# A change to a kernel

A Trainium2 kernel in raw Bass. Each change is traced through the code before it is run; then its result is given, and at the end why.

## The inputs

From the reference program:

~~~python
D_MODEL = 1024
BATCH = 1
SEQ = 256
DEPTH = 2
GRID_W = 64
CTX_LEN = 256
N_MIXERS = 4
EPS = 1e-6
ROPE_THETA = 10000.0
Q_BLOCK = 128
FNET_GROUPS = 8
FNET_GROUP_DIM = D_MODEL // FNET_GROUPS
DIFF_HEAD_DIM = 64
DIFF_HEADS = D_MODEL // (2 * DIFF_HEAD_DIM)
HGRN_EXPAND = 128
HGRN_HEADS = D_MODEL // HGRN_EXPAND
HGRN_HEAD_V = D_MODEL // HGRN_HEADS
HGRN_FORGET_DIM = HGRN_HEADS * HGRN_EXPAND
HGRN_CHUNK = 64
GQA_HEAD_DIM = 128
GQA_Q_HEADS = D_MODEL // GQA_HEAD_DIM
GQA_KV_HEADS = 2
GQA_GROUP = GQA_Q_HEADS // GQA_KV_HEADS
D_FF = -(-8 * D_MODEL // (3 * 256)) * 256
N_FNET_LAYERS = len(range(0, DEPTH, N_MIXERS))
N_DIFF_LAYERS = len(range(1, DEPTH, N_MIXERS))
N_HGRN_LAYERS = len(range(2, DEPTH, N_MIXERS))
N_GQA_LAYERS = len(range(3, DEPTH, N_MIXERS))
DEPTH_2 = 1
N_META = 16
MLA_HEADS = 8
MLA_NOPE = 128
MLA_ROPE = 64
MLA_V = 128
MLA_Q_RANK = 256
MLA_KV_RANK = 256
MLA_WIDTH = MLA_HEADS * MLA_V
ROPE_BASE = 10000.0
NA_HEADS = 16
NA_HEAD_DIM = 64
def setup_inputs(seed=0):
    out = dict(first_inputs(seed))
    for name, value in second_inputs(seed + 1).items():
        if name != "x":
            out[name + "_2"] = value
    return out
def setup_inputs(seed=0):
    import zlib
    import numpy as np
    out = dict(_drawn_inputs(seed))
    spreads = {}
    factors = {'fnet_b_out': 7.473,
     'diff_q_gain': 8.0,
     'diff_k_gain': 8.0,
     'diff_lambda': 2.975,
     'diff_subln_gain': 5.308,
     'norm_w_2': 5.962,
     'q_lat_norm_w_2': 8.0,
     'kv_lat_norm_w_2': 8.0,
     'mla_qn_w_2': 8.0,
     'mla_qpe_w_2': 8.0,
     'mla_kn_w_2': 8.0,
     'mla_kpe_w_2': 8.0,
     'na_q_norm_w_2': 8.0,
     'na_k_norm_w_2': 8.0,
     'na_meta_bias_2': 3.872}
    for name, (base, spread) in spreads.items():
        noise = np.random.default_rng([zlib.crc32(name.encode()), seed]).standard_normal(out[name].shape)
        drawn = base * np.exp(spread * noise) if base else spread * noise
        out[name] = jnp.asarray(drawn.astype(out[name].dtype))
    for name, factor in factors.items():
        out[name] = (out[name] * factor).astype(out[name].dtype)
    return out
~~~

## The kernel

This version passes the check below. Parts that the changes do not touch are left out, as marked.

~~~python
import math
from contextlib import ExitStack
import numpy as np
import concourse.bass as bass
from concourse import mybir
F32 = mybir.dt.float32
F32R = mybir.dt.float32r
ACT = mybir.ActivationFunctionType
ALU = mybir.AluOpType
AX_X = mybir.AxisListType.X
P = 128
D = 1024
KD = D // P
L = 256
# ... lines 15 to 19 left out
D_FF = 2816
KF = D_FF // P
# ... lines 22 to 24 left out
N_META = 16
L2 = L + N_META
# ... lines 27 to 31 left out
SPLIT_SLOTS = 4
AHEAD = SPLIT_SLOTS
SLAB = 2048
HALF = SLAB // 2
# ... lines 36 to 45 left out
KEYS_W = 2 * NEAR + 2 * N_META
def shape_tables():
# ... lines 48 to 54 left out
    norm = 1.0 / math.sqrt(L * P)
# ... lines 56 to 85 left out
KEPT = sum(list(TABLE_COLS.values())[:N_KEPT])
FOURIER = 2 * P + L
SPAN = 30 + 32
PAR_ROWS = {"norm_gain": 4 * KD, "fnet_b": KD, "norm_w": KD, "q_lat": 2, "kv_lat": 2, "subln": 1, "dq": 1,
            "dk": 1, "qn": 1, "kn": 1, "qpe": 1, "kpe": 1, "naq": 1, "nak": 1, "lam_a": 1, "lam_b": 1,
            "c": KD, "c_ctx": KD}
PAR_AT = {}
for _name, _n in PAR_ROWS.items():
    PAR_AT[_name] = sum(PAR_ROWS[x] for x in list(PAR_ROWS)[:list(PAR_ROWS).index(_name)])
N_PAR = sum(PAR_ROWS.values())
N_ADA = 2 * 6 * KD
# ... lines 97 to 101 left out
    at, out = 0, {}
# ... lines 103 to 107 left out
G = slab_starts()
# ... lines 109 to 124 left out
        ADA_SLABS.append(dict(group=_g, p=_i // 2, half=_i % 2, slot=_slot,
                              use=sum(x["slot"] == _slot for x in ADA_SLABS)))
# ... lines 127 to 132 left out
def build(nc, d, out):
    with ExitStack() as ctx:
        def sb(name, shape, dt=F32):
            return ctx.enter_context(nc.sbuf_tensor(name, shape, dt))
        def sem(name):
            return ctx.enter_context(nc.semaphore(name))
        ps = ctx.enter_context(nc.psum_tensor("ps", [P, 8, 512], F32))
        x_lat = sb("x_lat", [P, KD, L])
        x_ctx = sb("x_ctx", [P, KD, LC])
        x_meta = sb("x_meta", [P, KD, N_META])
        HW = L2 + L
        hh = sb("hh", [P, KD, HW], F32R)
        hl = sb("hl", [P, KD, HW], F32R)
# ... lines 146 to 148 left out
        wh = sb("wh", [P, SPLIT_SLOTS, HALF], F32R)
        wl = sb("wl", [P, SPLIT_SLOTS, HALF], F32R)
        big = sb("big", [P, 13824])
        tab = sb("tab", [P, KEPT])
        ex = sb("ex", [P, 2, 2, 512])
        sq = sb("sq", [P, 2, HW])
        rstd = sb("rstd", [P, 2, HW])
        nrm = sb("nrm", [P, 2, HW])
        t1 = sb("t1", [P, L2])
        rows = big[:, 12000:12000 + 2 * P]
        par = sb("par", [P, N_ADA + N_PAR])
        ada = sb("ada", [P, 2, 6 * KD, 2])
# ... lines 161 to 168 left out
        flat_ex = ex[:].rearrange("p a b c -> p (a b c)")
        gsc = sb("gsc", [P, 2, 2, KD, 2])
# ... lines 171 to 173 left out
        sml = sb("sml", [P, 16])
# ... lines 175 to 182 left out
        T, at = {}, 0
# ... lines 184 to 186 left out
        def view(at, n, pattern=None, **kw):
# ... lines 188 to 232 left out
        bias = view(6400 + 8 * KEYS_W, 4 * KEYS_W, "p (s n) -> p s n", s=4)
# ... lines 234 to 257 left out
        def par_of(name, k=0, n=1):
            at = N_ADA + PAR_AT[name] + k
            return par[:, at:at + n]
# ... lines 261 to 277 left out
        split = sem("half_split")
        used = sem("half_used")
# ... lines 280 to 295 left out
        s_sum = sem("norm_summed")
        s_added = sem("norm_squares_added")
        s_rstd = sem("norm_rstd")
        s_mul = sem("norm_scaled")
        s_hh = sem("norm_rounded")
# ... lines 301 to 307 stand in the diff
        s_f1s = sem("fnet_inner_scaled")
        s_f2 = sem("fnet_outer")
        s_f2a = sem("fnet_rounded")
        s_f2v = sem("fnet_split")
        s_opa = sem("outproj_biased")
        s_x = sem("x_updated")
        s_silu = sem("gate_silu")
        s_fin = sem("ffn_tile_complete")
        s_act = sem("act_written")
        s_ar = sem("act_rounded")
        s_as = sem("act_split")
        s_unit = sem("unit_done")
# ... lines 320 to 388 left out
        def round_half(act, q, at):
            act.wait_ge(landed[at // 2 % RAW_SLOTS], 2 * (q - at) + 16 * (at // 2 // RAW_SLOTS + 1))
            positive(act, used, q - SPLIT_SLOTS + 1)
            for v, place in half_parts(at):
                ins = nc.scalar.activation(place(wh), v, ACT.Copy)
            ins.then_inc(rounded, 1)
        def split_low(dve, q, at):
            dve.wait_ge(rounded, q + 1)
            for v, place in half_parts(at):
                ins = nc.vector.tensor_tensor(place(wl), v, place(wh).bitcast(F32), ALU.subtract)
            ins.then_inc(split, 1)
        def load_slab(sp, g, at, src, k, n):
# ... lines 401 to 404 left out
            sp.dma_start(raw[:, at % RAW_SLOTS, 0:k * n].rearrange("p (k n) -> p k n", k=k),
                         src.rearrange("(k p) n -> p k n", p=P)).then_inc(landed[at % RAW_SLOTS], 16)
        def tile_of(which, at, k, n):
            return which[:, at % SPLIT_SLOTS, 0:k * n].rearrange("p (k n) -> p k n", k=k)
        def product(o, w_hi, w_lo, m_hi, m_lo, first, last, **kw):
            nc.tensor.matmul(o, w_hi, m_hi, start=first, stop=False, **kw)
            nc.tensor.matmul(o, w_hi, m_lo, start=False, stop=False, **kw)
            return nc.tensor.matmul(o, w_lo, m_hi, start=False, stop=last, **kw)
        def round_next(act, q, n=1):
            for h in range(q, q + n):
                if h + AHEAD < 2 * G["end"]:
                    round_half(act, h + AHEAD, h + AHEAD)
        def split_next(dve, q, n=1):
            for h in range(q, q + n):
                if h + AHEAD < 2 * G["end"]:
                    split_low(dve, h + AHEAD, h + AHEAD)
        def mod_parts(layer, n, ctx_too):
            sec = 0 if n == 0 else 3
            parts = [(lambda k: x_lat[:, k, :], 0, L, lambda k: gsc[:, layer, n, k, 0:1],
                      lambda k: ada[:, layer, sec * KD + k, 0:1])]
            if ctx_too:
                parts.append((lambda k: x_ctx[:, k, :], L, LC, lambda k: gsc[:, layer, n, k, 1:2],
                              lambda k: ada[:, layer, sec * KD + k, 1:2]))
# ... lines 428 to 443 stand in the diff
            "ffn1": (KD, D, mod_parts(1, 1, False), hh, hl),
            "second": (KD, D, [(lambda k: x_lat[:, k, :], 0, L, lambda k: par_of("norm_w", k), None),
                               (meta_of, L, N_META, lambda k: par_of("norm_w", k), None)],
                       hh, hl),
            "lat": (2, MLA_RANK, [(lambda k: lat32[:, k, 0:L], 0, L, lambda k: par_of("q_lat", k), None),
# ... lines 449 to 451 left out
        BASE, SPLIT_BASE, at = {}, {}, 0
# ... lines 453 to 457 left out
        ORDER = list(NORMS)
        SUMS = {"ffn0": [(5, 0, NT)], "diff": [(0, 0, NT)], "ffn1": [(7, 0, L)],
# ... lines 460 to 465 left out
        def norm_square(act, name, k):
            _, _, parts, _, _ = NORMS[name]
            b = BASE[name]
            if name in X_OF:
                act.wait_ge(s_x, X_OF[name] + k + 1)
            if name in GATHERED and k >= 2:
                act.wait_ge(s_added, added_before(name, max(k - 2, 1)))
            elif k >= 2:
                act.wait_ge(s_sum, b + k - 1)
            at = 0
            for src, _, w, _, _ in parts:
                ins = nc.scalar.activation(sq[:, k % 2, at:at + w], src(k), ACT.Square)
                at += w
            ins.then_inc(s_sq, 1)
        def norm_rstd(act, link, name):
            tiles, dim, parts, _, _ = NORMS[name]
            n = sum(p[2] for p in parts)
            act.wait_ge(s_sum, BASE[name] + tiles)
            for bank, a, b in SUMS[name]:
                ins = nc.scalar.activation(rstd[:, 1, a:b], ps[:, bank, 0:b - a], ACT.Ln, bias=eps_c[:, 0:1],
# ... lines 486 to 495 stand in the diff
                act.wait_ge(s_mul, BASE[name] + k + 1)
                at = 0
                for src, off, w, _, shift in parts:
                    ins = nc.scalar.activation(hi[:, k, off:off + w], norm_place(src, k, at, w), ACT.Identity,
                                               bias=shift(k) if shift else 0.0)
                    at += w
                ins.then_inc(s_hh, 1)
        def norm_act(act, link, name):
            for k in range(NORMS[name][0]):
                norm_square(act, name, k)
            norm_rstd(act, link, name)
            if NORMS[name][3] is not None:
# ... lines 508 to 513 stand in the diff
            def scaled(k):
                if k >= 2:
                    dve.wait_ge(s_h, b + k - 1)
                at = 0
                for src, _, w, scale, _ in parts:
                    ins = nc.vector.scalar_tensor_tensor(out=norm_place(src, k, at, w), in0=src(k),
                                                         scalar=scale(k), in1=rstd[:, 0, at:at + w],
                                                         op0=ALU.mult, op1=ALU.mult)
                    at += w
                ins.then_inc(s_mul, 1)
            def shifted(k):
                dve.wait_ge(s_mul, b + k + 1)
                if hi is not None:
                    dve.wait_ge(s_hh, sb_ + k + 1)
                at = 0
                for part, off, w, _, shift in parts:
                    src = norm_place(part, k, at, w)
                    if hi is None:
                        ins = nc.vector.tensor_scalar(h32[:, k, off:off + w], src, shift(k), None, ALU.add)
                    else:
                        ins = nc.vector.scalar_tensor_tensor(
                            out=lo[:, k, off:off + w], in0=src, scalar=shift(k) if shift else 0.0,
                            in1=hi[:, k, off:off + w].bitcast(F32), op0=ALU.add, op1=ALU.subtract)
                    at += w
                ins.then_inc(s_h, 1)
            scaled(0)
            for k in range(tiles):
                if between:
                    between(k)
                if k + 1 < tiles:
                    scaled(k + 1)
                shifted(k)
        def squares_added(pool, name):
            n = sum(p[2] for p in NORMS[name][2])
            for k in range(1, N_ADDED):
                pool.wait_ge(s_sq, BASE[name] + k + 1)
# ... lines 550 to 554 left out
                nc.gpsimd.tensor_tensor(sq_acc[:, 0:n], first, sq[:, k % 2, 0:n], ALU.add).then_inc(s_added, 1)
        def norm_sum(pe, name, k):
            tiles, _, parts, _, _ = NORMS[name]
            if name in GATHERED and k < N_ADDED:
                if k == N_ADDED - 1:
                    pe.wait_ge(s_added, added_before(name, k))
                    bank, a, b = SUMS[name][0]
                    nc.tensor.matmul(ps[:, bank, 0:b - a], T["ones"], sq_acc[:, a:b], start=True, stop=False)\
                        .then_inc(s_sum, N_ADDED)
                return
            pe.wait_ge(s_sq, BASE[name] + k + 1)
            for bank, a, b in SUMS[name]:
                ins = nc.tensor.matmul(ps[:, bank, 0:b - a], T["ones"], sq[:, k % 2, a:b], start=(k == 0),
                                       stop=(k == tiles - 1))
            ins.then_inc(s_sum, 1)
# ... lines 570 to 572 left out
        def unit(kind, q, k, col, cols, width, frees, **kw):
            return dict(kind=kind, q=q, k=k, col=col, cols=cols, w=width, frees=frees, **kw)
        def seg(dst, a, b):
            return (dst, a, b)
        DIFF_UNITS, LAT_UNITS, GATE_UNITS, MLA_UNITS, NA_GATE_UNITS, NA_UNITS = [], [], [], [], [], []
# ... lines 578 to 581 left out
        for s in range(4):
            for h in (2 * s, 2 * s + 1):
                DIFF_UNITS.append(unit("head", 2 * DQ_G[s] + h % 2, KD, 0, P, L, 1,
                                       red="half", dim=64, gain="dq", rope=("cos_d", "sin_d", L), out=[],
                                       dst=dq[:, h, :]))
            for t in range(4):
# ... lines 588 to 594 stand in the diff
        LAT_UNITS.append(unit("head", 2 * G["kpe"] + 1, KD, 0, P, L2, 2, red="half", dim=64,
                              gain="kpe", rope=("cos_m", "sin_m", L2), out=[],
                              dst=[(slice(0, 64), slice(0, L2), kp[0:64, :]),
                                   (slice(64, P), slice(0, L), kp[64:P, N_META:L2]),
                                   (slice(64, P), slice(L, L2), kp[64:P, 0:N_META])]))
        KPE = LAT_UNITS[-1]
# ... lines 601 to 607 left out
        def key_value_units(h2):
            q = 2 * UKV_G[h2 // 2] + h2 % 2
            keys = [unit("head", q, 2, j * 256, P, L2, 0, red="ones", dim=128, gain="kn", rope=None,
                         out=[seg(kn[:, 2 * h2 + j, :], 0, L2)] if j == 0 else
                         [seg(kn[:, 2 * h2 + j, 0:N_META], L, L2), seg(kn[:, 2 * h2 + j, N_META:L2], 0, L)],
                         src=L) for j in range(2)]
# ... lines 614 to 622 left out
        for s in range(4):
            second, third = na_v[s][1:]
# ... lines 625 to 644 left out
        for u, bank in zip(na_v[3], (6, 5, 6)):
# ... lines 646 to 683 left out
        def unit_out(u):
            bank = u["bank"]
# ... lines 686 to 688 left out
        def unit_done(eng, u):
            if u["frees"]:
                eng.wait_ge(used, u["q"] + 1)
            else:
                eng.wait_ge(s_unit, u["mid"])
# ... lines 694 to 713 left out
                ins = nc.tensor.matmul(ps[32 * (k % 4):32 * (k % 4) + N_META, u["bank"], 0:256], x_meta[:, k, :],
                                       raw[:, q // 2 % RAW_SLOTS, k * 256:(k + 1) * 256], start=(k < 4), stop=(k >= 4))
# ... lines 716 to 753 left out
        def unit_sum(pe, u):
            h, m = u["h"], u["cols"]
            pe.wait_ge(s_usq, h + 1)
            positive(pe, s_urs, h - 1)
            nc.tensor.matmul(ps[0:m, 3 + h % 2, 0:u["w"]], T[u["red"]][0:m, 0:m],
                             square_of(u), start=True, stop=True).then_inc(s_usum, 1)
# ... lines 760 to 763 left out
        def unit_inverse(act, link, u):
            m, w = u["cols"], u["w"]
            act.wait_ge(s_usum, u["h"] + 1)
            positive(act, s_unrm, u["h"] - 1)
            inverse = inverse_of(u)
            link(nc.scalar.activation(inverse, ps[0:m, 3 + u["h"] % 2, 0:w], ACT.Ln,
                                      bias=eps_c[0:m, 0:1], scale=1.0 / u["dim"]))
            nc.scalar.activation(inverse, inverse, ACT.Exp, scale=-0.5).then_inc(s_urs, 1)
# ... lines 772 to 794 left out
        def units_act(act, link, phase, halves=True):
            lag = phase[0]["lag"]
            for i in range(len(phase) + lag):
                if i < len(phase):
                    u = phase[i]
                    if u["kind"] == "head":
                        unit_square(act, u)
                    else:
                        unit_done(act, u)
                    if u["kind"] not in ("head", "meta", "latent"):
                        f = ACT.Silu if u["kind"] == "silu" else ACT.Copy
                        if type(u["dst"]) is list:
                            for c, place in enumerate(u["dst"]):
                                ins = nc.scalar.activation(place, unit_out(u)[:, c * P:(c + 1) * P], f)
                        else:
                            ins = nc.scalar.activation(u["dst"], unit_out(u), f)
                        ins.then_inc(s_ucp, 1)
                if i >= lag and phase[i - lag]["kind"] == "head":
                    unit_inverse(act, link, phase[i - lag])
                for q in halves_after(phase, i) if halves else ():
                    round_next(act, q)
        def meta_summed(dve, link, u):
            unit_done(dve, u)
            part = [ps[32 * j:32 * j + N_META, u["bank"], 0:256] for j in range(4)]
# ... lines 819 to 824 left out
        def units_dve(dve, link, mark, phase, halves=True):
# ... lines 826 to 864 left out
            done = [u for u in phase if u.get("rope")]
# ... lines 866 to 894 left out
        def att_pe(pe, a, tail, last_unit):
            for i in range(a["steps"] + 6):
# ... lines 897 to 908 left out
                if i % 2 == 1 and 0 <= (i - 5) // 2 < a["heads"]:
# ... lines 910 to 916 left out
                    part = P // a["pair"]
# ... lines 918 to 941 left out
        def att_act(act, link, a, last_unit):
            diff = a["name"] == "diff"
            for i in range(a["steps"] + 10):
# ... lines 945 to 948 left out
                if i < a["steps"]:
                    for c in range(a["maps"]):
                        act.wait_ge(s_mx, a["s0"] + i + 1)
                        src = ps[:, score_bank(a, i, c), 0:a["keys"]]
# ... lines 953 to 978 left out
                if diff and i % 2 == 0 and 0 <= (i - 6) // 2 < a["heads"]:
# ... lines 980 to 982 left out
                    link(nc.scalar.activation(rstd[:, 1, 0:L], ps[:, 6 + h % 2, L:2 * L], ACT.Ln, bias=eps_c[:, 0:1],
                                              scale=1.0 / P))
# ... lines 985 to 1155 left out
        PART_AT, parts = {}, [(g, k) for g in range(4) for k in range(4)]
# ... lines 1157 to 1237 left out
        def na_act(act, link):
            for i in range(NA_STEPS + 5):
                if i == 2:
                    units_act(act, link, NA_UNITS[-1:], False)
                if i < NA_STEPS:
                    n = KEYS[i % 2]
                    for c in range(2):
                        act.wait_ge(s_mx, na_max_done(i) - 1 + c)
                        nc.scalar.activation(ex3[:, i % 3, c, 0:n], ex3[:, i % 3, c, 0:n], ACT.Exp, scale=-1.0,
                                             bias=nm[:, i % 3, c:c + 1],
# ... lines 1248 to 1265 left out
        def na_dve(dve, link, mark):
            nc.vector.memset(wTs[0:112, :, :], 0.0).then_inc(s_sides, 1)
            dve.wait_ge(s_gap, 2)
            for i in range(NA_STEPS + 6):
# ... lines 1270 to 1272 left out
                if i < NA_STEPS:
# ... lines 1274 to 1278 left out
                    for c in range(2):
                        if t == 0:
                            dve.wait_ge(s_bias, 2 * f + c + 1)
                        nc.vector.tensor_tensor_reduce(
                            out=ex3[:, i % 3, c, 0:n], in0=ps[:, (i % 2) * 2 + c, 0:n],
                            in1=bias[:, (2 * f + c) % 4, off:off + n], scale=-1.0, scalar=3.0e38,
                            op0=ALU.add, op1=ALU.min, accum_out=nm[:, i % 3, c:c + 1]).then_inc(s_mx, 1)
                if 1 <= i <= NA_STEPS:
# ... lines 1287 to 1289 left out
                    dve.wait_ge(v_ch, mark(nc.vector.reciprocal(rc[:, j % 3, 0:2], sm[:, j % 3, 0:2])))
                    nc.vector.tensor_tensor(ex3[:, j % 3, :, 0:n], ex3[:, j % 3, :, 0:n],
                                            bass.AP(tensor=rc, offset=2 * (j % 3), ap=[[6, P], [1, 2], [0, n]]),
                                            ALU.mult).then_inc(s_w, 1)
                if i == 2:
                    meta_summed(dve, link, NA_UNITS[-1])
                if i % 2 == 1 and 0 <= (i - 5) // 2 < 8:
# ... lines 1297 to 1300 left out
                    nc.vector.tensor_tensor(nrm[:, f % 2, 0:L], ps[:, 6, 0:L], ng[:, f, :],
                                            ALU.mult).then_inc(s_on, 1)
# ... lines 1303 to 1306 left out
        def outproj_part(pe, q, m, ks, n, first_wait):
            pe.wait_ge(split, q + 1)
# ... lines 1309 to 1312 left out
        def outproj_pe(pe, halves, n, base, norm, first_wait, between=None, before=()):
            for m, q in enumerate(halves):
                pe.wait_ge(split, q + 1)
                if m >= 4:
                    pe.wait_ge(s_x, base + m - 3)
                whv, wlv = tile_of(wh, q, KD, P), tile_of(wl, q, KD, P)
                for k in range(KD):
# ... lines 1320 to 1322 left out
                        first_wait(k)
                    ins = product(ps[:, m % 4, 0:n], whv[:, k, :], wlv[:, k, :], hh[:, k, 0:n], hl[:, k, 0:n],
                                  k == 0, k == KD - 1)
                ins.then_inc(used, 1)
                if m >= 2:
# ... lines 1328 to 1335 stand in the diff
        v_count = [0]
        a_count = [0]
        @block.sync
        def _(sp):
            def load(g, src, k, n):
                load_slab(sp, g, g, src, k, n)
            sp.dma_start(rows[0:N_PAR, P:2 * P], d["params"]).then_inc(s_rows, 16)
            sp.dma_start(tab[:, 0:FIRST], d["tables"][:, 0:FIRST]).then_inc(s_rows, 16)
            sp.dma_start(rows[0:N_ADA, 0:P], d["b_ada"]).then_inc(s_rows, 16)
# ... lines 1345 to 1347 left out
            sp.dma_start(meta_in[0:N_META, :], d["meta_tokens_2"]).then_inc(s_xin[2], 16)
            sp.dma_start(big[:, TRIG_AT:TRIG_AT + FOURIER], d["fourier"]).then_inc(s_four, 16)
# ... lines 1350 to 1405 left out
            def ffn1(i, t, at):
# ... lines 1407 to 1521 left out
        def _(act):
            def link(ins):
                a_count[0] += 1
                ins.then_inc(a_ch, 1)
                act.wait_ge(a_ch, a_count[0])
# ... lines 1527 to 1547 left out
            for part in range(2):
                c = slice(part * 512, (part + 1) * 512)
                for a in range(2):
                    nc.scalar.activation(half_sum[a][:, c], xin[:, 2 * a + 1, c], ACT.Copy,
                                         scale=tok_rstd[:, 2 * a + 1:2 * a + 2]).then_inc(s_second, 1)
# ... lines 1553 to 1560 left out
            for g in range(KD):
# ... lines 1562 to 1567 left out
                nc.scalar.activation(m[:, :, 0:P + 1:P],
                                     ps[:, b, 0:2 * P + 2].rearrange("p (s n) -> p s n", s=2)[:, :, 0:P + 1:P],
                                     ACT.Copy).then_inc(s_f2q, 1)
# ... lines 1571 to 1574 left out
                nc.scalar.activation(by_column(hh[:, g, 0:NT]), by_row(mixed[:, g % 2, :]), ACT.Copy).then_inc(s_f2a, 1)
            for m, q in enumerate(FNET_OUT_Q):
                act.wait_ge(used, q + 1)
                if m >= 2:
                    act.wait_ge(s_x, m - 1)
                nc.scalar.activation(ex[:, m % 2, 0, :], ps[:, m % 4, :], ACT.Identity, scale=1.0,
                                     bias=par_of("fnet_b", m)).then_inc(s_opa, 1)
# ... lines 1582 to 1588 left out
            def silu_gate(i, j, n, gtile, q):
                act.wait_ge(used, q + 1)
                positive(act, s_act, gtile + 2 * i + j - 1)
                nc.scalar.activation(nrm[:, j, 0:n], ps[:, j, 0:n], ACT.Silu).then_inc(s_silu, 1)
            def act_round(layer, k, at, n, q0):
                if type(k) is not int or k >= 2:
                    act.wait_ge(used, k + (q0 - 1))
# ... lines 1596 to 1605 stand in the diff
                for k in range(2):
                    act_round(layer, k + 2, k, n, q0)
                    round_next(act, q0 + k)
                with act.Fori(0, 2) as i:
                    for j in range(8):
                        act_round(layer, i * 8 + (j + 4), j, n, q0)
                        round_half(act, i * 8 + (q0 + 2 + j + AHEAD), q0 + 2 + j + AHEAD)
                act.wait_ge(s_act, (layer + 1) * KF)
                act_round(layer, 20, 20, n, q0)
                nc.scalar.activation(hh[:, 0, 0:n], big[:, 21 * n:22 * n], ACT.Copy).then_inc(s_ar, 1)
                for k in range(18, 20):
# ... lines 1617 to 1623 stand in the diff
                norm_round(act, norm, key_rounds if layer else None)
                if layer == 0:
                    round_next(act, q0 + 21)
            act.wait_ge(s_hh, KD)
            nc.scalar.preload_act_table(ACT.Silu)
            q = 2 * G["ffn0_in"]
            def first_rounds(layer, n, q0):
                act.wait_ge(s_act, layer * KF + 2)
# ... lines 1632 to 1642 left out
                for t in range(2):
                    ffn0_turn(2 * i + 1 + t, q + 4 + 4 * t)
            for t in (9, 10):
                ffn0_turn(t, q + 4 * t)
            ffn_out(0, G["ffn0_out"], NT, "diff")
# ... lines 1648 to 1662 stand in the diff
                    round_half(act, first + (j + AHEAD), at + j + AHEAD)
                    if j < 2:
# ... lines 1665 to 1687 stand in the diff
                ins = nc.scalar.activation(x_tok[:, 0, c * 512:(c + 1) * 512], ps[:, 4 + c, :], ACT.Copy)
            ins.then_inc(s_xta, 1)
            units_act(act, link, GATE_UNITS)
            exp_and_ln()
            units_act(act, link, MLA_UNITS)
# ... lines 1693 to 1699 left out
        def _(dve):
            def link(ins):
                v_count[0] += 1
                ins.then_inc(v_ch, 1)
                dve.wait_ge(v_ch, v_count[0])
            def mark(ins):
# ... lines 1706 to 1713 left out
            nc.vector.tensor_copy(par[:, :], ps[:, 0, 0:N_ADA + N_PAR]).then_inc(s_turn_v, 1)
# ... lines 1715 to 1728 left out
            def ada_group_out(gi):
# ... lines 1730 to 1732 left out
                nc.vector.tensor_tensor(
# ... lines 1734 to 1736 left out
                    ALU.add).then_inc(s_adav, n)
# ... lines 1738 to 1857 left out
            for m, q in enumerate(FNET_OUT_Q):
                dve.wait_ge(s_opa, m + 1)
                add_gated(ex[:, m % 2, 0, :], 0, 2, m, L, 0, x_lat, 0)
                add_gated(ex[:, m % 2, 0, :], 0, 2, m, LC, L, x_ctx, 1).then_inc(s_x, 1)
# ... lines 1862 to 1868 left out
            def up_times_gate(i, j, n, tile, q):
                dve.wait_ge(used, q + 1)
                dve.wait_ge(s_silu, tile + 2 * i + j + 1)
                nc.vector.tensor_tensor(big[:, bass.ds(i * (2 * n) + j * n, n)], nrm[:, j, 0:n],
                                        ps[:, 2 + j, 0:n], ALU.mult).then_inc(s_act, 1)
            def act_split(layer, k, at, n, q0):
                dve.wait_ge(s_ar, k + (layer * KF + 1))
                nc.vector.tensor_tensor(al[:, at % 2, 0:n], big[:, bass.ds(k * n, n)],
                                        ah[:, at % 2, 0:n].bitcast(F32), ALU.subtract).then_inc(s_as, 1)
            def query_latent(k):
                if k in (0, 3):
# ... lines 1880 to 1888 stand in the diff
                    late_out()
                    dve.wait_ge(s_adav, 24)
                    scaled_gain(1, 0)
                    scaled_gain(1, 1)
# ... lines 1893 to 1900 left out
                dve.wait_ge(s_ar, (layer + 1) * KF)
                nc.vector.tensor_tensor(hl[:, 0, 0:n], big[:, 21 * n:22 * n], hh[:, 0, 0:n].bitcast(F32),
                                        ALU.subtract).then_inc(s_as, 1)
                for k in range(18, 20):
                    split_next(dve, q0 + k)
                for m in range(KD):
                    if m < KD - 1:
                        dve.wait_ge(s_fin, layer * (KD - 1) + m + 1)
                    else:
                        dve.wait_ge(used, q0 + KF)
                    ins = add_gated(ps[:, m, :], layer, 5, m, L, 0, x_lat, 0)
                    if layer == 0:
# ... lines 1913 to 1927 stand in the diff
            def late_products(j, odd, base, batch, landed_count, both):
                if j == 0 and not odd:
                    positive(dve, s_asum, batch)
                    nc.vector.tensor_copy(one_now, one_of[:, bass.ds(batch, 32)]).then_inc(s_one, 1)
# ... lines 1932 to 1976 left out
            dve.wait_ge(s_tab, 16)
            units_dve(dve, link, mark, DIFF_UNITS[:-1])
            att_dve(dve, link, mark, ATT["diff"], DIFF_UNITS[-1:])
            for m in range(KD):
# ... lines 1981 to 1990 stand in the diff
                    split_low(dve, first + (j + AHEAD), at + j + AHEAD)
                    if j >= 2:
                        up_times_gate(i, j - 2, L, KF, first + j)
# ... lines 1994 to 2016 stand in the diff
            mla_dve(dve, link, mark)
            units_dve(dve, link, mark, NA_GATE_UNITS)
            units_dve(dve, link, mark, NA_UNITS[:-1])
            na_dve(dve, link, mark)
            split_next(dve, OUT_Q + 4, 8)
            dve.wait_ge(s_part, 4)
            for b in range(4):
# ... lines 2024 to 2027 left out
                elif b == 3:
                    dve.wait_ge(used, 2 * G["end"])
                nc.vector.tensor_tensor(big[:, b * 512:(b + 1) * 512], ps[:, b, :],
                                        x_tok[:, b // 2, b % 2 * 512:(b % 2 + 1) * 512], ALU.add).then_inc(s_fov, 1)
        @block.tensor
        def _(pe):
            def stay_awake(n, bank, operand, width):
                for _ in range(n):
                    nc.tensor.matmul(ps[:, bank, 0:width], operand[:, 0:P], operand[:, 0:width], start=True, stop=True)
# ... lines 2037 to 2040 left out
            nc.tensor.transpose(ps[:, 0, N_ADA:N_ADA + N_PAR], rows[0:N_PAR, P:2 * P],
                                T["ident"][0:N_PAR, 0:N_PAR]).then_inc(s_turn, 1)
# ... lines 2043 to 2200 left out
            def half_ffn(q, at, n, bank, h_base=None, between=None):
                order = [(m, k) for m in range(2) for k in range(KD)] if h_base is None else \
                    [(m, k) for k in range(KD) for m in range(2)]
                for m, k in order:
                    if between and (m, k) == (1, 0):
                        between()
                    if k == 0:
                        pe.wait_ge(split, q + (m + 1))
                    if h_base is not None and m == 0:
                        pe.wait_ge(s_h, h_base + k + 1)
                    ins = product(ps[:, bank + m, 0:n], tile_of(wh, at + m, KD, P)[:, k, :],
                                  tile_of(wl, at + m, KD, P)[:, k, :], hh[:, k, 0:n], hl[:, k, 0:n], k == 0,
                                  k == KD - 1)
                    if k == KD - 1:
                        ins.then_inc(used, 1)
# ... lines 2216 to 2230 left out
            def ffn_out(layer, g0, n, norm, awake):
# ... lines 2232 to 2242 left out
                for m in range(KD):
# ... lines 2244 to 2251 left out
                    else:
                        ins.then_inc(used, 2)
                    if m >= 2 and m - 2 < N_ADDED - 1:
                        norm_sum(pe, norm, m - 2)
                if layer == 0:
                    pe.wait_ge(s_x, X_OF[norm] + 2)
# ... lines 2258 to 2282 left out
            pe.wait_ge(s_x, X_FFN0 + KD)
# ... lines 2284 to 2288 left out
            diff_out = [2 * G["diff_out"] + m for m in range(KD)]
            def head_split(k):
                pe.wait_ge(s_os, k + 1)
            def diff_tail(i):
                for m in {steps + 1: (0, 1), steps + 3: (2,), steps + 4: (3,)}.get(i, ()):
                    pe.wait_ge(s_ex, ATT["diff"]["maps"] * steps)
                    outproj_part(pe, diff_out[m], m, range(5), L, head_split)
# ... lines 2296 to 2321 stand in the diff
            for t in range(2):
                for m in range(KD):
                    ins = nc.tensor.transpose(ps[:, 4 + 2 * t + m // 4, m % 4 * P:(m % 4 + 1) * P],
                                              x_lat[:, m, t * P:(t + 1) * P], T["ident"])
            ins.then_inc(s_xt, 1)
            units_pe(pe, LAT_UNITS[2:-1], BASE["second"])
            for u in (KPE, GATE_UNITS[0]):
# ... lines 2329 to 2337 stand in the diff
            units_pe(pe, MLA_UNITS)
            pe.wait_ge(s_urdy, ROPED[-1]["r"] + 1)
            pe.wait_ge(s_unrm, max(u["h"] for u in MLA_UNITS if u["kind"] == "head") + 1)
            pe.wait_ge(s_ucp, max(u["c"] for u in MLA_UNITS if "c" in u) + 1)
            pe.wait_ge(s_meta, 3)
# ... lines 2343 to 2354 left out
            def out_half(k):
                q = OUT_Q + k
                pe.wait_ge(split, q + 1)
# ... lines 2358 to 2373 left out
                ins.then_inc(used, 1)
# ... lines 2375 to 2416 left out
~~~

## The check

Each version is built for the chip and then run in the instruction-level simulator with its race detector on. The run must end, and the outputs must be finite and agree with the reference within bounds. A version can fail by a data race, a semaphore race, a deadlock, NaN or inf, wrong values, a read of memory that it has not written, or a refusal by the build. The simulator fills memory that was never written with NaN and refuses most reads of bytes that still belong to an earlier tile.

## Change 1, to the kernel above

~~~diff
--- before.py
+++ after.py
@@ -301,7 +301,13 @@
         s_h = sem("norm_out")
         s_early = sem("unnormed_rows_rounded")
         s_rows2 = sem("unnormed_rows_split")
+        s_gate1 = sem("first_gates_scaled")
+        s_up1 = sem("first_ups_scaled")
+        s_early2 = sem("latent_rows_rounded")
+        s_rows3 = sem("latent_rows_split")
         s_latq = sem("query_latent_scaled")
+        s_metan = sem("meta_rows_normed")
+        s_metar = sem("meta_rows_rounded")
         s_f1 = sem("fnet_inner")
         s_f1a = sem("fnet_inner_out_act")
         s_f1v = sem("fnet_inner_out_dve")
@@ -428,16 +434,38 @@
             return parts
         def meta_of(k):
             return x_meta[:, k, :]
-        EARLY = HW - L
+        EARLY, EARLY_W = HW - L - 2, L + 2
         def early_round(act, k):
-            act.wait_ge(s_x, X_OF["second"] + k + 1)
-            nc.scalar.activation(hh[:, k, EARLY:HW], x_lat[:, k, :], ACT.Copy,
-                                 scale=par_of("norm_w", k)).then_inc(s_early, 1)
+            act.wait_ge(s_x, X_OF["ffn1"] + k + 1)
+            if k == 0:
+                for m in range(KD):
+                    nc.scalar.activation(hh[:, m, HW - 2:HW], shift_pair(m), ACT.Copy)
+            nc.scalar.activation(hh[:, k, EARLY:HW - 2], x_lat[:, k, :], ACT.Copy,
+                                 scale=gsc[:, 1, 1, k, 0:1]).then_inc(s_early, 1)
         def early_split(dve, k):
             dve.wait_ge(s_early, k + 1)
-            nc.vector.scalar_tensor_tensor(out=hl[:, k, EARLY:HW], in0=x_lat[:, k, :], scalar=par_of("norm_w", k),
-                                           in1=hh[:, k, EARLY:HW].bitcast(F32), op0=ALU.mult,
-                                           op1=ALU.subtract).then_inc(s_rows2, 1)
+            if k == 0:
+                for m in range(KD):
+                    nc.vector.tensor_tensor(hl[:, m, HW - 2:HW], shift_pair(m), hh[:, m, HW - 2:HW].bitcast(F32),
+                                            ALU.subtract)
+            nc.vector.scalar_tensor_tensor(out=hl[:, k, EARLY:HW - 2], in0=x_lat[:, k, :],
+                                           scalar=gsc[:, 1, 1, k, 0:1], in1=hh[:, k, EARLY:HW - 2].bitcast(F32),
+                                           op0=ALU.mult, op1=ALU.subtract).then_inc(s_rows2, 1)
+        def shift_pair(k):
+            at = (6 * KD + 3 * KD + k) * 2
+            return bass.AP(tensor=ada, offset=at, ap=[[4 * 6 * KD, P], [0, 2]])
+        first_tiles = flat_ex[:, 0:4 * L].rearrange("p (j n) -> p j n", j=4)
+        first_bias = sml[:, 8:12]
+        LATE_ROWS = HW - L
+        def latent_round(act, k):
+            act.wait_ge(s_x, X_OF["second"] + k + 1)
+            nc.scalar.activation(hh[:, k, LATE_ROWS:HW], x_lat[:, k, :], ACT.Copy,
+                                 scale=par_of("norm_w", k)).then_inc(s_early2, 1)
+        def latent_split(dve, k):
+            dve.wait_ge(s_early2, k + 1)
+            nc.vector.scalar_tensor_tensor(out=hl[:, k, LATE_ROWS:HW], in0=x_lat[:, k, :], scalar=par_of("norm_w", k),
+                                           in1=hh[:, k, LATE_ROWS:HW].bitcast(F32), op0=ALU.mult,
+                                           op1=ALU.subtract).then_inc(s_rows3, 1)
         NORMS = {
             "ffn0": (KD, D, mod_parts(0, 1, True), hh, hl),
             "diff": (KD, D, mod_parts(1, 0, True), hh, hl),
@@ -486,10 +514,27 @@
                                            scale=1.0 / dim)
             link(ins)
             nc.scalar.activation(rstd[:, 0, 0:n], rstd[:, 1, 0:n], ACT.Exp, scale=-0.5).then_inc(s_rstd, 1)
+        def meta_rows(which):
+            return which[:, :, L:L2]
+        def meta_scaled(dve, link):
+            link(nc.vector.tensor_tensor(x_meta[:, :, :], x_meta[:, :, :],
+                                         bass.AP(tensor=rstd, offset=L, ap=[[2 * HW, P], [0, KD], [1, N_META]]),
+                                         ALU.mult))
+            nc.vector.tensor_tensor(x_meta[:, :, :], x_meta[:, :, :],
+                                    bass.AP(tensor=par, offset=N_ADA + PAR_AT["norm_w"],
+                                            ap=[[N_ADA + N_PAR, P], [1, KD], [0, N_META]]),
+                                    ALU.mult).then_inc(s_metan, 1)
+        def meta_round(act):
+            act.wait_ge(s_metan, 1)
+            nc.scalar.activation(meta_rows(hh), x_meta[:, :, :], ACT.Copy).then_inc(s_metar, 1)
+        def meta_split(dve):
+            dve.wait_ge(s_metar, 1)
+            nc.vector.tensor_tensor(meta_rows(hl), x_meta[:, :, :], meta_rows(hh).bitcast(F32), ALU.subtract)
         def norm_place(src, k, at, w):
             return src(k) if src is meta_of else nrm[:, k % 2, at:at + w]
         def norm_round(act, name, between=None):
             tiles, _, parts, hi, _ = NORMS[name]
+            parts = [part for part in parts if part[0] is not meta_of]
             for k in range(tiles):
                 if between:
                     between(k)
@@ -508,6 +553,7 @@
                 norm_round(act, name)
         def norm_dve(dve, name, between=None):
             tiles, _, parts, hi, lo = NORMS[name]
+            parts = [part for part in parts if part[0] is not meta_of]
             b, sb_ = BASE[name], SPLIT_BASE[name]
             dve.wait_ge(s_rstd, ORDER.index(name) + 1)
             positive(dve, s_h, b)
@@ -588,7 +634,7 @@
                 DIFF_UNITS.append(unit("token", 2 * DV_G[s] + 1, KD, 0, 256, P, 2 * (t == 3), tok=t * P,
                                        dst=dv[:, t, s * 256:(s + 1) * 256]))
         for m in range(2):
-            LAT_UNITS.append(unit("latent", 2 * G["lat"] + m, KD, 0, P, L, 1, src=EARLY, rows=(hh, hl),
+            LAT_UNITS.append(unit("latent", 2 * G["lat"] + m, KD, 0, P, L, 1, src=LATE_ROWS, rows=(hh, hl),
                                   dst=lat32[:, m, 0:L]))
         for m in range(2):
             LAT_UNITS.append(unit("copy", 2 * G["lat"] + 2 + m, KD, 0, P, L2, 1, dst=lat32[:, m, L:HW]))
@@ -1328,8 +1374,6 @@
                     norm_sum(pe, norm, m - 2)
                 if between:
                     between(m, q)
-            norm_sum(pe, norm, KD - 2)
-            norm_sum(pe, norm, KD - 1)
         X_FNET, X_FFN0, X_DIFF, X_FFN1 = 0, 8, 16, 24
         X_OF = {"ffn0": X_FNET, "diff": X_FFN0, "ffn1": X_DIFF, "second": X_FFN1}
         block = ctx.enter_context(nc.Block())
@@ -1596,10 +1640,8 @@
                 nc.scalar.activation(ah[:, at % 2, 0:n], big[:, bass.ds(k * n, n)], ACT.Copy)\
                     .then_inc(s_ar, 1)
             def key_rounds(k):
-                if k == 5:
-                    for u in LAT_UNITS[:2]:
-                        unit_done(act, u)
-                        round_next(act, u["q"])
+                if k == 0:
+                    meta_round(act)
             def ffn_out(layer, g0, n, norm):
                 q0 = 2 * g0
                 exp_and_ln()
@@ -1617,7 +1659,7 @@
                     round_next(act, q0 + k)
                 for m in range(KD):
                     if layer == 1:
-                        early_round(act, m)
+                        latent_round(act, m)
                     norm_square(act, norm, m)
                 round_next(act, q0 + 20, 2 if layer == 1 else 1)
                 norm_rstd(act, link, norm)
@@ -1648,15 +1690,19 @@
             units_act(act, link, DIFF_UNITS[:-1])
             att_act(act, link, ATT["diff"], DIFF_UNITS[-1:])
             for m in range(KD):
-                if m >= 1:
-                    norm_square(act, "ffn1", m - 1)
-                if m == KD - 1:
-                    norm_square(act, "ffn1", m)
-                round_next(act, 2 * G["diff_out"] + m)
+                if m < KD - 1:
+                    round_next(act, 2 * G["diff_out"] + m)
+                early_round(act, m)
+                norm_square(act, "ffn1", m)
+            round_next(act, 2 * G["diff_out"] + KD - 1)
             norm_rstd(act, link, "ffn1")
-            norm_round(act, "ffn1")
+            q1 = 2 * G["ffn1_in"]
+            def second_turn_rounds(k):
+                if k == 2:
+                    for j in range(2):
+                        round_half(act, q1 + j + AHEAD, q1 + j + AHEAD)
+            norm_round(act, "ffn1", second_turn_rounds)
             nc.scalar.preload_act_table(ACT.Silu)
-            q1 = 2 * G["ffn1_in"]
             def ffn1_turn(i, at):
                 first = i * 4 + q1
                 for j in range(4):
@@ -1665,23 +1711,29 @@
                         silu_gate(i, j, L, KF, first + j)
                     if j == 1 and type(i) is int and i == 10:
                         first_rounds(1, L, 2 * G["ffn1_out"])
-            ffn1_turn(0, q1)
+            act.wait_ge(s_gate1, 1)
+            for j in range(2):
+                nc.scalar.activation(nrm[:, j, 0:L], first_tiles[:, j, :], ACT.Silu, bias=first_bias[:, j:j + 1])\
+                    .then_inc(s_silu, 1)
+            for j in (2, 3):
+                round_half(act, q1 + j + AHEAD, q1 + j + AHEAD)
             with act.Fori(0, 4) as i:
                 for t in range(2):
                     ffn1_turn(2 * i + 1 + t, q1 + 4 + 4 * t)
             for t in (9, 10):
                 ffn1_turn(t, q1 + 4 * t)
             ffn_out(1, G["ffn1_out"], L, "second")
-            units_act(act, link, LAT_UNITS[2:4])
+            units_act(act, link, LAT_UNITS[:4])
             act.wait_ge(s_ucp, LAT_UNITS[3]["c"] + 1)
             act.wait_ge(s_latq, 2)
             for k in range(2):
                 norm_square(act, "lat", k)
             unit_square(act, KPE)
-            round_next(act, KPE["q"] - 1, 2)
+            round_next(act, KPE["q"] - 1)
+            unit_inverse(act, link, KPE)
             norm_rstd(act, link, "lat")
-            unit_inverse(act, link, KPE)
             norm_round(act, "lat")
+            round_next(act, KPE["q"])
             act.wait_ge(s_xt, 1)
             act.wait_ge(s_h, BASE["second"] + KD)
             for c in range(2):
@@ -1880,9 +1932,8 @@
                     u = LAT_UNITS[k // 3]
                     unit_done(dve, u)
                     nc.vector.tensor_tensor(u["dst"], unit_out(u), rstd[:, 0, 0:L], ALU.mult).then_inc(s_latq, 1)
-                elif k == 5:
-                    for u in LAT_UNITS[:2]:
-                        split_next(dve, u["q"])
+                if k == 0:
+                    meta_split(dve)
             def ffn_out(layer, g0, n, norm):
                 q0 = 2 * g0
                 if layer == 0:
@@ -1913,15 +1964,17 @@
                         ins = add_gated(ps[:, m, :], layer, 5, m, LC, L, x_ctx, 1)
                     ins.then_inc(s_x, 1)
                     if layer == 1 and m >= 1:
-                        early_split(dve, m - 1)
+                        latent_split(dve, m - 1)
                 if layer == 0:
                     split_next(dve, q0 + 20)
                     dve.wait_ge(s_x, X_FFN0 + KD)
                     norm_dve(dve, norm)
                     split_next(dve, q0 + 21)
                 else:
-                    early_split(dve, KD - 1)
+                    latent_split(dve, KD - 1)
                     split_next(dve, q0 + 20, 2)
+                    dve.wait_ge(s_rstd, ORDER.index(norm) + 1)
+                    meta_scaled(dve, link)
                     norm_dve(dve, norm, query_latent)
             norm_dve(dve, "ffn0")
             q = 2 * G["ffn0_in"]
@@ -1981,10 +2034,33 @@
                 q = 2 * G["diff_out"] + m
                 dve.wait_ge(used, q + 1)
                 add_gated(ps[:, m % 4, :], 1, 2, m, L, 0, x_lat, 0).then_inc(s_x, 1)
-                split_next(dve, q)
-            dve.wait_ge(s_x, X_DIFF + KD)
-            norm_dve(dve, "ffn1")
+                if m < KD - 1:
+                    split_next(dve, q)
+                early_split(dve, m)
+            split_next(dve, 2 * G["diff_out"] + KD - 1)
             q1 = 2 * G["ffn1_in"]
+            def second_turn_splits(k):
+                if k == 2:
+                    for j in range(2):
+                        split_low(dve, q1 + j + AHEAD, q1 + j + AHEAD)
+            norm_dve(dve, "ffn1", second_turn_splits)
+            def first_scaled(j, done):
+                nc.vector.tensor_copy(first_bias[:, j:j + 2], ps[:, 4 + j:6 + j, L:L + 1])
+                for t in (j, j + 1):
+                    ins = nc.vector.tensor_tensor(first_tiles[:, t, :], ps[:, 4 + t, 0:L], rstd[:, 0, 0:L], ALU.mult)
+                ins.then_inc(done, 1)
+            dve.wait_ge(used, q1 + 2)
+            first_scaled(0, s_gate1)
+            dve.wait_ge(used, q1 + 4)
+            first_scaled(2, s_up1)
+            for j in (2, 3):
+                split_low(dve, q1 + j + AHEAD, q1 + j + AHEAD)
+            dve.wait_ge(s_up1, 1)
+            for j in range(2):
+                dve.wait_ge(s_silu, KF + j + 1)
+                nc.vector.scalar_tensor_tensor(out=big[:, j * L:(j + 1) * L], in0=first_tiles[:, 2 + j, :],
+                                               scalar=first_bias[:, 2 + j:3 + j], in1=nrm[:, j, 0:L],
+                                               op0=ALU.add, op1=ALU.mult).then_inc(s_act, 1)
             def ffn1_turn(i, at):
                 first = i * 4 + q1
                 for j in range(4):
@@ -1994,23 +2070,22 @@
                     if j == 2 and type(i) is int and i == 10:
                         for k in range(2):
                             act_split(1, k, k, L, 0)
-            ffn1_turn(0, q1)
             with dve.Fori(0, 4) as i:
                 for t in range(2):
                     ffn1_turn(2 * i + 1 + t, q1 + 4 + 4 * t)
             for t in (9, 10):
                 ffn1_turn(t, q1 + 4 * t)
             ffn_out(1, G["ffn1_out"], L, "second")
-            units_dve(dve, link, mark, LAT_UNITS[2:4])
+            units_dve(dve, link, mark, LAT_UNITS[:4])
             dve.wait_ge(s_xt, 1)
             dve.wait_ge(s_h, BASE["second"] + KD)
             for c in range(2):
                 ins = nc.vector.tensor_copy(x_tok[:, 1, c * 512:(c + 1) * 512], ps[:, 6 + c, :])
             ins.then_inc(s_xtv, 1)
-            split_next(dve, KPE["q"] - 1, 2)
+            split_next(dve, KPE["q"] - 1)
+            units_dve(dve, link, mark, LAT_UNITS[-1:], False)
             norm_dve(dve, "lat")
-            dve.wait_ge(s_h, BASE["lat"] + 2)
-            units_dve(dve, link, mark, LAT_UNITS[-1:], False)
+            split_next(dve, KPE["q"])
             link(nc.vector.memset(mv[0:32 + N_META, 2, :], 0.0))
             units_dve(dve, link, mark, GATE_UNITS)
             units_dve(dve, link, mark, MLA_UNITS)
@@ -2296,26 +2371,44 @@
             att_pe(pe, ATT["diff"], diff_tail, lambda: units_pe(pe, DIFF_UNITS[-1:]))
             outproj_pe(pe, diff_out, L, X_DIFF, "ffn1", head_split,
                        before=[(m, k) for m in range(4) for k in range(5)])
-            stay_awake(6, 6, tab, 2 * P)
             q1 = 2 * G["ffn1_in"]
+            def unnormed_half(at, bank):
+                pe.wait_ge(split, at + 2)
+                for k in range(KD):
+                    pe.wait_ge(s_rows2, k + 1)
+                    n = slice(EARLY, HW)
+                    for m in range(2):
+                        ins = product(ps[:, bank + m, 0:EARLY_W], tile_of(wh, at + m, KD, P)[:, k, :],
+                                      tile_of(wl, at + m, KD, P)[:, k, :], hh[:, k, n], hl[:, k, n], k == 0,
+                                      k == KD - 1)
+                        if k == KD - 1:
+                            ins.then_inc(used, 1)
+                    if bank == 4 and k == 3:
+                        norm_sum(pe, "ffn1", KD - 2)
+                        norm_sum(pe, "ffn1", KD - 1)
             def ffn1_turn(i, at, h_base=None):
                 first = i * 4 + q1
                 positive(pe, s_silu, i * 2 + KF)
                 half_ffn(first, at, L, 0, h_base)
                 positive(pe, s_act, i * 2 + KF)
                 half_ffn(first + 2, at + 2, L, 2)
-            ffn1_turn(0, q1, BASE["ffn1"])
-            with pe.Fori(0, 5) as i:
+            unnormed_half(q1, 4)
+            pe.wait_ge(s_rstd, ORDER.index("ffn1") + 1)
+            unnormed_half(q1 + 2, 6)
+            half_ffn(q1 + 4, q1 + 4, L, 0, BASE["ffn1"])
+            half_ffn(q1 + 6, q1 + 6, L, 2)
+            ffn1_turn(2, q1 + 8)
+            with pe.Fori(0, 4) as i:
                 for t in range(2):
-                    ffn1_turn(2 * i + 1 + t, q1 + 4 + 4 * t)
+                    ffn1_turn(2 * i + 3 + t, q1 + 12 + 4 * t)
             ffn_out(1, G["ffn1_out"], L, "second", (3, 0))
             for u in LAT_UNITS[:2]:
                 unit_start(pe, u, True)
             for k in range(KD):
-                pe.wait_ge(s_rows2, k + 1)
+                pe.wait_ge(s_rows3, k + 1)
                 for u in LAT_UNITS[:2]:
                     unit_tile(u, k)
-                if k == 4:
+                if k == 5:
                     for j in range(N_ADDED - 1, KD):
                         norm_sum(pe, "second", j)
             pe.wait_ge(s_x, X_FFN1 + KD)
@@ -2329,9 +2422,10 @@
                 unit_start(pe, u, True)
                 for k in range(KD):
                     unit_tile(u, k)
+                    if u is not KPE and k == 3:
+                        unit_sum(pe, KPE)
             pe.wait_ge(s_xtv, 1)
             norm_pe(pe, "lat")
-            unit_sum(pe, KPE)
             units_pe(pe, GATE_UNITS, before=1)
             pe.wait_ge(s_h, BASE["lat"] + 2)
             pe.wait_ge(s_xta, 1)
~~~

### Trace

1. Hunks in order.
 - Six semaphores are added.
 - `EARLY` becomes 270 with width 258. `early_round` and `early_split` now serve ffn1 rows with two shift columns. `latent_round` and `latent_split` take columns 272..527. `first_tiles` lies in `ex`, `first_bias` in `sml[:, 8:12]`.
 - `meta_scaled`, `meta_round` and `meta_split` replace the meta part of `norm_round` and `norm_dve`.
 - Latent units use `LATE_ROWS`.
 - `outproj_pe` loses its last two `norm_sum` calls.
 - ACT: `key_rounds`, the diff output loop, the first ffn1 turn, and the KPE order change.
 - DVE: the same places.
 - PE: `unnormed_half` on banks 4..7, a loop over turns 3..10, `s_rows3`, and the KPE sum moved earlier.

2. Algebra of the first turn. Columns 270..525 hold x times `gsc`, and 526..527 hold the shift. The product gives W·(gx) in columns 0..255 of the bank and W·shift in 256 and 257. `first_scaled` multiplies by `rstd[:, 0, 0:L]` and copies column L as the bias. ACT computes Silu(tile + bias); DVE computes (up + bias) * gate. That equals the normalised product. `shift_pair` has offset (48+24+k)*2 with row 192. `ada` is [P,2,48,2], so this is layer 1, section 3, stream 0, as `mod_parts` reads. Correct.

3. Who writes the shift columns before PE reads them? ACT writes eight pairs at k == 0, then the row that increments `s_early`. DVE waits for it, writes eight pairs of `hl`, and its next instruction increments `s_rows2`. PE waits `s_rows2 >= k+1`. The skill pages give ACT and DVE as strict FIFO, but call for waits on true same-engine dependences; here the readers are on other engines and wait for a later completion. Earlier readers of these columns are diff unit matmuls, which precede the outproj behind `s_x`. Closed.

4. Diff output loop, m = 0: ACT rounds diff_out+4 after `used`, waits `s_x` 25-16 in relative terms (the first of the batch), writes the early row, and squares. DVE increments `s_x`, splits, then waits `s_early` 1. No cycle. m = 4: `norm_square` waits for `s_added`, raised by GpSimd after square 2; PE's product 4 has a bank release that needs `s_x` of m = 1. m = 7: it waits `s_added` again, raised after square 5, and `outproj_pe` calls `norm_sum` for 0..5 inside its loop. ACT defers the final `round_next`, and DVE defers its split equally. The first unnormed half needs q1 and q1+1 only, rounded at m = 4 and 5. Closed.

5. Are sums 6 and 7 issued for ffn1? `if bank == 4 and k == 3` issues both in bank 7. They wait for squares 7 and 8, which ACT produces without needing `used` from this half. `norm_rstd` then meets base+8. For any other caller of `outproj_pe` the removed sums would be missing, and a norm waiting for base+8 would never start. The printed file has one call, with "ffn1". The parameters `between` and `n` suggest another could exist, but the PE code for the Fourier projection is left out, so this remains a risk and no finding.

6. Bank 7: it holds ffn1 sums, and `unnormed_half(q1 + 2, 6)` also writes it. PE waits `s_rstd` first, and ACT increments that after the linked Ln read of bank 7. Different-engine collisions on one bank and quadrant are a hardware error per the Trainium skill's PSUM page, so this wait matters. It is present. Banks 4 and 5 are untouched by the sums.

7. Slots: `second_turn_rounds` at k == 2 rounds q1+4 and q1+5, waiting `used` q1+1 and q1+2. These come from the first unnormed half, which does not need `s_h`. DVE waits for the same rounds before `scaled(3)`. ACT has finished `hh` tiles 0 and 1 and needs nothing of DVE until after rounding. Then q1+6 and q1+7 follow, needing `used` q1+3 and q1+4. Counter order is 4,5,6,7 on both engines. Turn 1 on PE takes q1+4..q1+7, turn 2 takes q1+8, and the loop takes turns 2i+3+t with `at` q1+12+4t, the same slots modulo 4. The last is turn 10. Closed.

8. Silu counts: two increments give KF+2; turn 2 waits KF+4, reached after turn 1. `s_act` gets two increments before turn 1's gates, which wait KF+1 and KF+2 before rewriting `nrm[0]` and `nrm[1]`. ACT writes `nrm` in the first turn after `s_gate1`, which DVE raises after `norm_dve`. `dve.wait_ge(s_up1, 1)` covers the pointer scalar read that the skill's vector page reports as stale without a wait.

9. Is `tensor_copy(first_bias[:, j:j + 2], ps[:, 4 + j:6 + j, L:L + 1])` legal? Two elements per partition, PSUM to SBUF, fp32. The shapes are [P,2] against [P,2,1]; element counts agree, and whether the builder insists on rank is not shown. Reads spanning banks are allowed, and PE is not then writing 4 or 5. For j = 2, `used` q1+4 closes banks 6 and 7. Other users of `sml[:, 8:12]` are left out.

10. Meta rows: the `rstd` pattern has row 2*HW and offset L, matching [P,2,528]; `par` steps one column per tile. The two in-place multiplies are joined by `link`. ACT waits `s_metan`, and DVE waits `s_metar` at k == 0 before the first `s_h` of second. Thus any reader behind `s_h` sees rows 256..271. Neither part remains in the norm loops, so nothing is scaled twice.

11. Latent rows: columns 272..527 are disjoint from 0..271. Moving the late sums to k == 5 needs `s_rows3` 6, produced before DVE waits `s_rstd`. No cycle. `units_act(LAT_UNITS[:4])` takes over the two removed rounds, and `units_dve` the splits. Halves lat+2 and lat+3 were already prepared by `round_next(q0 + 20, 2)`, so PE reaches the copy units. How `units_dve` treats kind "latent" is left out.

12. KPE: ACT now waits for its sum before `norm_rstd("lat")`. PE issues it at k == 3 of `GATE_UNITS[0]`, whose half was split earlier, and the extra waits are the square and `s_urs` h-1, met by earlier heads. `split_next(KPE["q"])` follows `norm_dve("lat")`, as ACT's round follows `norm_round`. No cycle. Would `norm_rstd("lat")` overwrite the inverse? `inverse_of` is left out. The old order wrote the inverse before DVE had read `rstd[:, 0]`, so it is not that row; `rstd[:, 1]` is not excluded by the printed lines.

13. Weighing. No printed line gives a certain failure. The riskiest new access is the reuse of bank 7 by the second unnormed half, closed by `pe.wait_ge(s_rstd, ORDER.index("ffn1") + 1)`. The residual risks are an unseen second caller of `outproj_pe`, which would be a deadlock, and the buffer behind `inverse_of`, which would be a race. The forecast is a pass.

Verdict before the run: it passes the check (chance of passing: 64 in 100).

### Result

The version passed the check. It also gave the right result on a Trainium2 chip.

## Why change 1 passed

A near version failed with a data race:

~~~text
RaceCondition: Single-core race (core 0)
READ(hl) without proper synchronization with prior op WRITE(hl) which is DVE instruction #886, but this READ is only synchronized with DVE instructions through #885.
Prior Instruction I-5103 : DVE TensorTensor wait:S[meta_rows_rounded]>=1 out=[dt.float32r@hl_set+256:[[4224, 128], [528, 8], [1, 16]]] in=[dt.float32@x_meta_set:[[128, 128], [1, 128]], dt.float32@hh_set+256:[[4224, 128], [528, 8], [1, 16]]] op=AluOpType.subtract 
[cut]
~~~

From that version to this one:

~~~diff
--- before.py
+++ after.py
@@ -1933,5 +1933,5 @@
                     unit_done(dve, u)
                     nc.vector.tensor_tensor(u["dst"], unit_out(u), rstd[:, 0, 0:L], ALU.mult).then_inc(s_latq, 1)
-                elif k == 1:
+                if k == 0:
                     meta_split(dve)
             def ffn_out(layer, g0, n, norm):
~~~

The new `meta_split` writes `hl` columns 256 to 271 of all eight tiles and carries no increment. Its only cover is a later DVE increment of `s_h`. `norm_dve` runs `scaled(0)`, then `between(k)`, `scaled(k + 1)` and `shifted(k)`, so `if k == 0:` puts the split ahead of `shifted(0)`, which raises the first `s_h` of "second". A wait for that count therefore covers the meta rows of every tile.

The near version called it under `elif k == 1:`. There `shifted(0)` had already raised `s_h`, and the next DVE instruction was the split. The message fits: the write is DVE #886, waiting on `meta_rows_rounded` and writing `hl_set+256` with eight tiles of 16, while the read is synchronized only through #885, likely the instruction of `shifted(0)`. The printed part of the message does not give the reading instruction; likely it is the PE product on tile 0 of a latent copy unit of width `L2`.

The plain `if` matters too: 0 is in `(0, 3)`, so an `elif k == 0` would never run (not run).

The rule comes from the code and the message: a write without its own increment is covered, for a reader on another engine, by a later compute increment of the writing engine that the reader waits for.

The trace in hindsight. The forecast was right. Step 10 decided it, with `s_metar` waited "at k == 0 before the first `s_h` of second", though step 13 ranked bank 7 as the riskiest place instead.

Step 4 miscounts `s_x` twice. "waits `s_x` 25-16": `X_OF["ffn1"]` is 16, so at m = 0 the wait is for 17, or 1 within the batch, where 25-16 gives 9. "needs `s_x` of m = 1": at m = 4 the wait is base + 1, which the update of m = 0 meets.

Step 3 errs on "Earlier readers of these columns are diff unit matmuls": the diff rows are the latent and context columns, 256 + 256 by the sizes in the inputs, so they end before columns 526 and 527. The ordering it gives matters for the early rows below column 512, not for the shift columns.

The pass settles, for the checker, step 5's second caller of `outproj_pe`, step 9's copy shape and step 12's inverse buffer. Steps 5, 9, 11 and 12 rested partly on left-out lines.

To carry over. When a write without its own increment is slipped into a loop that signals per tile, check that it is issued before the first increment any of its readers waits for, above all if it writes all tiles at once.
